# A change to a kernel

A Trainium2 kernel in Tile. Each change is traced through the code before it is run; then its result is given, and at the end why.

## The inputs

From the reference program:

~~~python
D_MODEL = 1024
BATCH = 1
SEQ = 256
DEPTH = 2
CTX_LEN = 256
GRID_W = 64
EPS = 1e-6
CHUNK = 64
CONV_W = 5
S5_WIDTH = D_MODEL // 2
S5_GROUP = 16
S5_GROUPS = S5_WIDTH // S5_GROUP
S5_STATE = 64
GDN_DK = 128
GDN_DV = 128
GDN_WIDTH = D_MODEL // 2
GDN_HEADS = GDN_WIDTH // GDN_DV
GDN_CONV_CH = 2 * GDN_HEADS * GDN_DK + GDN_WIDTH
M2_WIDTH = D_MODEL
M2_HEADDIM = 64
M2_HEADS = M2_WIDTH // M2_HEADDIM
M2_GROUPS = 2
M2_HPG = M2_HEADS // M2_GROUPS
M2_STATE = 128
M2_CONV_CH = M2_WIDTH + 2 * M2_GROUPS * M2_STATE
MIX_WIDTH = S5_WIDTH + GDN_WIDTH + M2_WIDTH
IN_SIZES = (S5_WIDTH, GDN_CONV_CH, GDN_WIDTH, 2 * GDN_HEADS, 2 * GDN_HEADS,
            M2_WIDTH, M2_CONV_CH, 2 * M2_HEADS)
D_IN = sum(IN_SIZES)
D_FF = 256 * ((8 * D_MODEL // 3 + 255) // 256)
N_EXPERTS = 8
TOP_K = 2
F32 = jnp.float32
kernel_name = "hybrid_s5_gdn_ssd_moe_prefix_dit"
~~~

The reference program's inputs, by name, type and shape:

~~~text
x: float32 [1, 256, 1024]
c: float32 [1, 1024]
ctx: float32 [1, 256, 1024]
c_ctx: float32 [1024]
ada_w: float32 [2, 1024, 6144]
ada_b: float32 [2, 6144]
norm1_g: float32 [2, 1024]
norm2_g: float32 [2, 1024]
w_in: float32 [2, 1024, 5168]
w_out: float32 [2, 2048, 1024]
s5_lam_re: float32 [2, 2, 32, 64]
s5_lam_im: float32 [2, 2, 32, 64]
s5_b_re: float32 [2, 2, 32, 64, 16]
s5_b_im: float32 [2, 2, 32, 64, 16]
s5_c_re: float32 [2, 2, 32, 16, 64]
s5_c_im: float32 [2, 2, 32, 16, 64]
s5_log_dt: float32 [2, 2, 32]
s5_d: float32 [2, 512]
s5_w_glu: float32 [2, 512, 512]
gdn_conv_w: float32 [2, 5, 1536]
gdn_a_log: float32 [2, 2, 4]
gdn_dt_bias: float32 [2, 2, 4]
gdn_norm_g: float32 [2, 128]
m2_conv_w: float32 [2, 5, 1536]
m2_conv_b: float32 [2, 1536]
m2_a_log: float32 [2, 2, 16]
m2_dt_bias: float32 [2, 2, 16]
m2_d: float32 [2, 16]
m2_norm_g: float32 [2, 1024]
ffn_w_gate: float32 [1, 1024, 2816]
ffn_w_up: float32 [1, 1024, 2816]
ffn_w_down: float32 [1, 2816, 1024]
moe_router: float32 [1, 1024, 8]
moe_w_gate: float32 [1, 8, 1024, 2816]
moe_w_up: float32 [1, 8, 1024, 2816]
moe_w_down: float32 [1, 8, 2816, 1024]
final_norm_g: float32 [1024]
~~~

## The kernel

This version passes the check below. Parts that the changes do not touch are left out, as marked.

~~~python
from contextlib import ExitStack, contextmanager
from itertools import chain, cycle
import numpy as np
import concourse.bass as bass
import concourse.tile as tile
from concourse import mybir
from concourse._compat import with_exitstack
F32 = mybir.dt.float32
F32R = mybir.dt.float32r
I32 = mybir.dt.int32
AF = mybir.ActivationFunctionType
OP = mybir.AluOpType
# ... lines 13 to 15 left out
KT = 8
T = 512
NC0 = 256
FF = 2816
# ... lines 20 to 22 left out
U0, QKV0, ZG0, ZM0, XBC0 = 0, 512, 2048, 2576, 3600
# ... lines 24 to 31 left out
Q1 = dict(
    pb=1.62, sc=1.5, tl=0.9, th=0.5, nb=7.2, db=1.9, ab1=3.54, ab2=1.86, sb=4.22, u=1.0, st=1.69, qkv=1.0, g0=2.0,
    gd=1.0, gl=1.1, g1=2.0, xb=2.0, m2=3.98, yo0=5.0, yo1=1.6, yo2=5.0, yo3=4.98, parts=10, w=1.4, gdl=3.71, gdo=1.0,
    m2o=4.0, m2g=4.0, qk=1.0, qq=1.0, qv=1.0, sm=0.7, gi1=1.0, gl3=1.1, sg=3.5, qo=(1, 0, 2), gx=0, wr=3, wh=4, wl=4,
    st_=4, yr=2, iv=5, b_in=4, b_xt=3, b_xe=4, b_E=5, mm=(0, 1, 5), px=(2, 3, 4), bg=(6, 7), ad=(7,), so=(6, 5),
    m2b=(0, 1))
Q = [Q0, Q1]
# ... lines 39 to 44 left out
def _cst():
# ... lines 46 to 48 left out
    for b in LEVELS:
        mf = ((r // b) % 2 == 1) & (c // b == r // b - 1)
        out += [mf, mf.T]
# ... lines 52 to 64 left out
def in_tile(c0):
    return c0 // 128 if c0 < ZM0 else 20 + (c0 - ZM0) // 128
def group_order():
    return [par * 16 + 4 * q + j for q in range(4) for par in range(2) for j in range(4)]
class Net:
    def __init__(self, ctx, tc, A, out, dump=None):
        self.tc, self.nc, self.A, self.out, self.dump = tc, tc.nc, A, out, dump or {}
# ... lines 72 to 74 left out
        self.wpool = self.wstack.enter_context(tc.tile_pool(name="wts", bufs=2, side="right"))
        self.dram = ctx.enter_context(tc.tile_pool(name="scr", bufs=1, space=DRAM))
        self.psum = ctx.enter_context(tc.tile_pool(name="psum", bufs=1, space=PSUM))
        self.psum_split(mm=(0, 1), px=(2, 3), bg=(4, 5, 6, 7), ad=(6, 7))
# ... lines 79 to 105 left out
        self.mods = [c.tile([128, 48, 2], F32, name=f"mods{l}") for l in range(2)]
        self.xT = c.tile([128, KT, T], F32, name="xT")
    @contextmanager
    def band(self, b):
        tc, outer = self.tc, self.cur
        if b == outer:
            yield
            return
        self.cur, old = b, tc.cur_priority
        tc.cur_priority = self.bands.get(b, int(b * 100000))
        yield
        self.bands[b] = tc.cur_priority
        self.cur, tc.cur_priority = outer, old
    def pool(self, name, side="left", wait="tile"):
        q = ExitStack()
        return q.enter_context(self.tc.tile_pool(name=name, bufs=1, side=side, reuse_waits=wait)), q
# ... lines 122 to 124 left out
    def psum_split(self, **banks):
        self.turn = {tag: cycle(ids) for tag, ids in banks.items()}
    def ps(self, tag="px"):
        return self.psum.tile([128, 512], F32, name=f"bank{next(self.turn[tag])}")
    def mm(self, *a, **k):
        return self.nc.tensor.matmul(*a, **k)
# ... lines 131 to 144 left out
    def ada(self, l, g, p, bufs, cw):
        nc = self.nc
        W = self.A["ada_w"][l][:, g * 2048:(g + 1) * 2048].rearrange("k (j c) -> k j c", j=4)
        ps = self.ps("ad")
        for c0 in range(0, 512, cw):
            for k in range(KT):
                w = p.tile([128, 4, cw], F32, name="ada", tag="ada", bufs=bufs)
                nc.sync.dma_start(w, W[k * 128:(k + 1) * 128, :, c0:c0 + cw])
                for j in range(4):
                    self.mm(ps[32 * j:32 * j + 32, c0:c0 + cw], self.sc[:, k, :], w[:, j], start=(k == 0), stop=(k == KT - 1),
                            tile_position=(0, 32 * j), skip_group_check=True)
        sb = p.tile([128, 4, cw], F32, name="adasb", tag="ada", bufs=bufs).rearrange("p j c -> p (j c)")[:, :512]
        nc.scalar.activation(sb, ps, AF.Copy)
        pt = self.ps("ad")
        for cb in range(4):
            nc.tensor.transpose(pt[:, cb * 128:(cb + 1) * 128], sb[:, cb * 128:(cb + 1) * 128], self.ident)
        src = pt.rearrange("p (cb j r) -> p j cb r", cb=4, j=4)[:, :, :, 0:2]
        dst = self.mods[l][:, g * 16:(g + 1) * 16, :].rearrange("p (j cb) m -> p j cb m", j=4)
        b = self.prm(l, "adab")[:, g * 16:(g + 1) * 16].rearrange("p (j cb) -> p j cb", j=4)
        for m in range(2):
            nc.vector.tensor_tensor(dst[:, :, :, m], src[:, :, :, m], b, op=OP.add)
    def mod_ab(self, l, which, ks=slice(0, KT)):
        nc, c = self.nc, self.cpool
        if (l, which) not in self.ma:
            self.ma[l, which] = c.tile([128, KT, 2], F32, name=f"ma{l}{which}")
        a = self.ma[l, which]
        g = self.prm(l, "n1g" if which == 0 else "n2g")
        sc = self.mods[l][:, which * 24 + 8:which * 24 + 16, :]
        for m in range(2):
            nc.vector.scalar_tensor_tensor(a[:, ks, m], sc[:, ks, m], 1.0, g[:, ks], op0=OP.add, op1=OP.mult)
        return a, self.mods[l][:, which * 24:which * 24 + 8, :]
    def first_inputs(self, p, pw, hH, hL):
        nc = self.nc
        with self.band(0):
            for k in range(0, KT, 4):
                nc.sync.dma_start(self.xT[:, k:k + 4], self.A["xT"].rearrange("(k p) t -> p k t", p=128)[:, k:k + 4])
        r = self.norm_stats(p, self.xT, 0)
        self.psum_split(ad=(6, 7), u=(2, 3, 4, 5))
        ws = [None] * 4
        pu = [self.ps("u") for j in range(4)]
        for q in range(4):
            ks = slice(2 * q, 2 * q + 2)
            with self.band(0):
                ps = self.ps("ad")
# ... lines 189 to 196 left out
                pt = self.ps("ad")
                nc.tensor.transpose(pt[:, 0:128], sb, self.ident)
                src = pt[:, 0:128].rearrange("p (s t r) -> p s t r", s=2, t=2)
                for m in range(2):
                    nc.vector.tensor_tensor(self.mods[0][:, 0:16, m].rearrange("p (s t) -> p s t", s=2)[:, :, ks],
                                            src[:, :, :, m],
                                            self.prm(0, "adab")[:, 0:16].rearrange("p (s t) -> p s t", s=2)[:, :, ks], op=OP.add)
                ab = self.mod_ab(0, 0, ks)
            with self.band(0.2):
                for k in (2 * q, 2 * q + 1):
                    self.norm_tile(p, self.xT, r, ab, hH, hL, k)
            with self.band(0.4):
                for j in range(4):
                    if ws[j] is None:
                        ws[j] = self.wload(self.A["w_in"][0][in_tile(U0 + 128 * j)], KT, 128, pw if j < 2 else None)
                    self.mm3(pu[j], ws[j], [(hH[:, k], hL[:, k]) for k in range(KT)], q == 0, q == 3, (2 * q, 2 * q + 1))
        self.psum_split(mm=(0, 1), px=(2, 3), bg=(4, 5, 6, 7), ad=(6, 7))
        return pu
    def rsqrt(self, pool, out, v, shape, s=1.0, e=EPS, tiles=None):
        nc = self.nc
        y0, h, t = tiles or [pool.tile(shape, F32, name=f"rs_{x}", tag=f"rs_{x}", bufs=1) for x in "yht"]
        nc.vector.tensor_scalar(h, v, s, e, op0=OP.mult, op1=OP.add)
        nc.scalar.activation(y0, v, AF.Abs_reciprocal_sqrt, scale=s, bias=self.epst[:, 0:1] if e else 0.0)
        nc.vector.tensor_mul(t, y0, y0)
        nc.vector.scalar_tensor_tensor(t, h, -0.5, t, op0=OP.mult, op1=OP.mult)
        nc.vector.scalar_tensor_tensor(out, t, 1.5, y0, op0=OP.add, op1=OP.mult)
    def norm_stats(self, pool, x, early):
        nc, n = self.nc, x.shape[2]
        ps = self.ps("mm")
        with self.band(early):
            acc = pool.tile([128, n], F32, name="nm_a", tag="nm_r")
            nc.scalar.activation(acc, x[:, 0], AF.Square)
            for k in range(1, KT):
                sq = pool.tile([128, n], F32, name="sq", tag="nm_t", bufs=2)
                nc.scalar.activation(sq, x[:, k], AF.Square)
                nc.vector.tensor_tensor(acc, acc, sq, op=OP.add)
            self.mm(ps[:, :n], self.ones, acc, start=True, stop=True)
# ... lines 234 to 246 stand in the diff
                ol = ol.rearrange("p (c r) -> p r c", r=4)
                ti = t.rearrange("p (r c) -> p r c", r=4)
            nc.scalar.activation(oh, ti, AF.Identity, bias=b[:, k, m:m + 1])
            nc.vector.scalar_tensor_tensor(ol, ti, b[:, k, m:m + 1], oh.bitcast(F32), op0=OP.add, op1=OP.subtract)
    def norm_mod(self, pool, ab, hH, hL, perm=False, early=0):
# ... lines 252 to 257 stand in the diff
        p, bh, bl = (keep, 4, 4) if keep else (self.wpool, q["wh"], q["wl"])
        out = []
        for k0 in range(0, nk, 4):
            n = min(4, nk - k0)
            w = self.wpool.tile([128, 512], F32, name="wr", tag="wr", bufs=q["wr"])[:, :n * ncol]
            wH = p.tile([128, 512], F32R, name="wH", bufs=bh)[:, :n * ncol]
            wL = p.tile([128, 512], F32R, name="wL", bufs=bl)[:, :n * ncol]
            with self.band(0 if keep else self.wband):
                nc.sync.dma_start(w, src[:, k0 * ncol:(k0 + n) * ncol])
                nc.scalar.activation(wH, w, AF.Copy)
                nc.vector.tensor_tensor(wL, w, wH.bitcast(F32), op=OP.subtract)
            wH, wL = [x.rearrange("p (k c) -> p k c", k=n) for x in (wH, wL)]
            out += [(wH[:, k, :], wL[:, k, :]) for k in range(n)]
        return out
    def mm3(self, ps, w, h, first, last, tiles=None):
        n = len(w)
        for i in tiles or range(n):
            (a, b), (c, d) = w[i], h[i]
            self.mm(ps, a, c, start=(first and i == 0), stop=False)
            self.mm(ps, a, d, start=False, stop=False)
            self.mm(ps, b, c, start=False, stop=(last and i == n - 1))
    def proj(self, l, c0, ncol, h, t0):
        src = self.A["w48"][l] if c0 is None else self.A["w_in"][l][in_tile(c0)]
        w = self.wload(src, KT, ncol)
        ps = self.ps("mm")
        n = T - t0
        o = t0 - (T - h[0].shape[2])
        self.mm3(ps[:ncol, :n], w,
                 [(h[0][:, k, o:], h[1][:, k, o:]) for k in range(KT)], True, True)
        return ps[:ncol, :n]
    def exp_acc(self, p, out, x, shape):
# ... lines 289 to 295 left out
        nc.vector.tensor_scalar(n, n, MAGIC, None, op0=OP.subtract)
# ... lines 297 to 306 left out
    def s5_tables(self, l, side, lo, hi, U=None, B=None, lam=None):
# ... lines 308 to 312 left out
        LD = d.tile([128, 6, 2, 2, 32], F32, name=f"LD{l}") if lam is None else None
        self.s5t = getattr(self, "s5t", {})
        self.s5t[l] = (GD, KD, VD, LD)
        with tc.tile_pool(name="s5tab", bufs=1, side=side, reuse_waits="tile") as p, self.band(lo):
# ... lines 317 to 327 left out
            nc.vector.tensor_scalar(n, n, MAGIC, None, op0=OP.subtract)
# ... lines 329 to 347 left out
            nc.vector.tensor_scalar(nr, lr, 1.0, None, op0=OP.subtract)
# ... lines 349 to 357 left out
            def cmul(outr, outi, xr, xi, yr, yi, shape):
# ... lines 359 to 363 left out
                nc.vector.tensor_tensor(outr, ta, tb, op=OP.subtract)
                nc.vector.tensor_tensor(outi, tc_, td, op=OP.add)
            if LD is not None:
# ... lines 367 to 378 left out
            if LD is not None:
# ... lines 380 to 388 left out
            for q in range(4):
                bcs.append(p.tile([128, 4, 8, 16], F32, name="bc", bufs=1))
# ... lines 391 to 395 left out
            for q in range(4):
# ... lines 397 to 410 left out
                with self.band(hi):
                    for x in range(2):
                        V = WV[x][:, :, 1]
                        VY = p.tile([128, 8, 8, 16], F32, name="VY", tag="W2", bufs=2)
# ... lines 415 to 421 left out
                    for x in range(2):
                        W = WV[x][:, :, 0]
# ... lines 424 to 431 left out
                    for h in range(2):
                        G = p.tile([128, 4, 2, 128], F32, name="G")
                        for gg in (0, 2):
                            ps = self.ps("bg")
# ... lines 436 to 440 left out
                        if U is None:
# ... lines 442 to 444 left out
                    ps = self.ps("bg")
                    for h in range(2):
                        for x in range(2):
                            for j in range(4):
                                gg = h * 4 + j
                                self.mm(ps[32 * j:32 * j + 32, h * 128:(h + 1) * 128],
                                        w0[x][:, gg].rearrange("p a i -> p (a i)"),
                                        WV[x][:, gg, 1, 0:8, :].rearrange("p k o -> p (k o)"), start=(x == 0), stop=(x == 1),
                                        skip_group_check=True)
                    for h in range(2):
                        for x in range(2):
                            for j in range(4):
                                gg = h * 4 + j
                                c0 = 256 + h * 16
                                self.mm(ps[32 * j:32 * j + 32, c0:c0 + 16],
                                        WV[x][:, gg, 0, 0:2, :].rearrange("p k i -> p (k i)"), WV[x][:, gg, 1, 0, :], start=(x == 0), stop=(x == 1),
                                        skip_group_check=True)
# ... lines 462 to 473 left out
    def s5_inputs(self, p, j, u, U):
        nc = self.nc
        UT = p.tile([64, 8, 8, 16], F32, name="s5UT", bufs=2)
        for sh in range(2):
            ps = self.ps("bg")
            for s in range(4):
                nc.tensor.transpose(ps[0:64, s * 128:(s + 1) * 128], u[:, sh * 4 + s::8], self.ident)
            for qq in range(2):
                src = ps[0:64, :].rearrange("p (s q j i) -> p s q j i", s=4, q=2, j=4)[:, :, qq]
                dst = UT[:, qq * 4:qq * 4 + 4, sh * 4:sh * 4 + 4, :].rearrange("p j s i -> p s j i")
                nc.scalar.activation(dst, src, AF.Copy)
        ps = self.ps("bg")
# ... lines 486 to 490 left out
    def s5_own(self, G, U, B, g0):
        nc = self.nc
        gs = slice(g0, g0 + 4)
        ps = self.ps("bg").rearrange("p (x j c) -> p x j c", x=2, j=4)
        for x in range(2):
            for j in range(4):
                self.mm(ps[:, x, j], G[:, j, x, :], U[:, g0 + j, :], start=True, stop=True, skip_group_check=True)
# ... lines 498 to 501 left out
    def s5_states(self, l, U, B, side):
        nc = self.nc
        GD = self.s5t[l][0]
        pt, qt = self.pool("s5tmp", side)
        for g0 in range(0, 32, 4):
            G = pt.tile([128, 4, 2, 128], F32, name="s5G", bufs=4)
            nc.sync.dma_start(G, GD[:, g0 // 8, g0 % 8:g0 % 8 + 4])
            self.s5_own(G, U, B, g0)
        qt.close()
    def s5_scan(self, l, p, B, lam):
        nc = self.nc
        XD = self.dram.tile([128, 4, 2, 8, 64], F32, name=f"XD{l}")
        def add(e, i0, n):
            d = 1 << e
            for k0 in range(0, n, 8):
                m = min(8, n - k0)
                i = i0 + 2 * d * k0
                dst = B[:, i:min(64, i + 2 * d * m):2 * d]
                src = B[:, i - d:min(64, i - d + 2 * d * m):2 * d]
# ... lines 521 to 527 stand in the diff
        for e in range(6):
            add(e, (2 << e) - 1, 32 >> e)
        for e in range(4, -1, -1):
            add(e, (3 << e) - 1, (32 >> e) - 1)
        bv = B.rearrange("p s x g -> p x g s")
        for q in range(4):
            gs = slice(q * 8, q * 8 + 8)
            for x in range(2):
                X = p.tile([128, 8, 64], F32, name="s5X", tag="s5t", bufs=Q[l]["st_"])
                nc.scalar.activation(X[0:64], bv[0:64, x, gs], AF.Copy)
                nc.scalar.activation(X[64:128, :, 0:32], bv[64:128, x, gs, 31::-1], AF.Copy)
                nc.scalar.activation(X[64:128, :, 32:64], bv[64:128, x, gs, 63:31:-1], AF.Copy)
                nc.sync.dma_start(XD[:, q, x], X)
        return XD
    def s5_out(self, l, uD, UD, XD, yD, t0, side):
        nc = self.nc
        GD, KD, VD, l8 = self.s5t[l]
        n = T - t0
        geD = self.dram.tile([128, 4, T], F32, name=f"geD{l}")
        p, q_ = self.pool("s5o", side)
        for gh in range(2):
            ysb = p.tile([128, 8, 8, 16], F32, name="s5y", bufs=1)
            for q in (2 * gh, 2 * gh + 1):
                gs = slice(q * 8, q * 8 + 8)
                U = p.tile([128, 8, 64], F32, name="s5U", bufs=1)
                nc.sync.dma_start(U, UD[:, gs])
                X = p.tile([128, 2, 8, 64], F32, name="s5X", bufs=1)
# ... lines 555 to 559 left out
                VY = []
                for x in range(2):
                    VY.append(p.tile([128, 8, 128], F32, name="s5V", bufs=2))
                    nc.sync.dma_start(VY[x], VD[:, q, x])
                ps = self.ps("so")
                for j in range(4):
                    for par in range(2):
                        o = ps[64 * par:64 * par + 64, j * 128:(j + 1) * 128]
                        gg = par * 4 + j
                        self.mm(o, U[:, gg, :], DT[:, gg, :], start=True, stop=False, skip_group_check=True)
                        for x in range(2):
                            self.mm(o, X[:, x, gg, :], VY[x][:, gg, :], start=False, stop=(x == 1), skip_group_check=True)
# ... lines 572 to 574 left out
            for par in range(2):
                u.append(p.tile([128, T], F32, name=f"s5u{par}", tag="s5u", bufs=2))
# ... lines 577 to 592 left out
        q_.close()
        with self.band((1 if l == 0 else 11) + Q[l]["sg"]):
            self.s5_gate(l, geD, yD, n, side)
    def s5_gate(self, l, geD, yD, n, side):
        nc = self.nc
        p, q_ = self.pool("s5g", side)
        gH = p.tile([128, 4, n], F32R, name="s5gH")
        gL = p.tile([128, 4, n], F32R, name="s5gL")
        for j in range(4):
# ... lines 602 to 604 left out
            nc.vector.tensor_tensor(gL[:, j], ge, gH[:, j].bitcast(F32), op=OP.subtract)
        for m in range(4):
            ge = p.tile([128, n], F32, name="s5ge", bufs=2)
            nc.sync.dma_start(ge, geD[:, m, 0:n])
            w = self.wload(self.A["s5_w_glu"][l][m], 4, 128)
            ps = self.ps("so")
            self.mm3(ps[:, :n], w,
# ... lines 612 to 616 left out
        q_.close()
    def smalls(self, l, p, tp, h):
        nc = self.nc
        ps = self.proj(l, None, 48, h, 0)
        smT = tp.tile([48, T], F32, name="smT")
# ... lines 622 to 650 left out
        nc.vector.tensor_tensor(laL, la4, laH.bitcast(F32), op=OP.subtract)
# ... lines 652 to 658 left out
        for d in range(2):
            self.mm(pc[:, d * 80:(d + 1) * 80], self.le if d == 0 else self.ge, lav[:, d], start=True, stop=True,
                    skip_group_check=True)
            self.mm(pc[:, 160 + d * 80:160 + (d + 1) * 80], self.gt if d == 0 else self.lt, lav[:, d], start=True,
                    stop=True, skip_group_check=True)
            self.mm(pc[:, 320 + d * 80:320 + (d + 1) * 80], self.ones, lav[:, d], start=True, stop=True,
                    skip_group_check=True)
# ... lines 666 to 673 left out
        ps = self.ps(tag)
# ... lines 675 to 683 left out
    def conv_silu(self, p, ps, w, b, out):
# ... lines 685 to 693 left out
        if b is None:
# ... lines 695 to 700 left out
    def gdn_tok(self, p, tp, src, n, out, ss, t_first, h):
        nc = self.nc
        ps = self.ps()
        nt = n // 128
        for i in range(nt):
            nc.tensor.transpose(ps[:, i * 128:(i + 1) * 128], src[:, i * 128:(i + 1) * 128], self.ident)
        if ss is not None:
# ... lines 708 to 711 left out
        if out is not None:
# ... lines 713 to 731 left out
    def gdn_prep(self, p, tp, kT, qT, bs, sm, t0):
        nc = self.nc
        sh = [128, 4, 128]
        kw, qw = [], {}
# ... lines 736 to 743 left out
        for t in range(4):
            sl = slice(t * 128, (t + 1) * 128)
            W = tp.tile(sh, F32, name="gd_W")
# ... lines 747 to 761 left out
        U, X = [], []
# ... lines 763 to 782 left out
    def gdn(self, l, p, kT, qT, vD, kD, prep, nrm, bs, ks, qss, sm, szD, yD, t0, b0):
        nc = self.nc
        kw, qw, x16 = prep
# ... lines 786 to 799 left out
        def inverses(gr):
            X = {}
# ... lines 802 to 807 left out
            for b in LEVELS:
                Z, W = {}, {}
# ... lines 810 to 820 left out
                for t, d in gr:
                    px = mm4(lambda h: W[t, d][:, h], lambda h: X[t, d][:, h])
# ... lines 823 to 830 left out
        def step(t, d, Y, last):
            sl = slice(t * 128, (t + 1) * 128)
# ... lines 833 to 848 left out
            pw = mm4(lambda h: Y[:, h], lambda h: r[:, h])
            if not last:
                vk = p.tile(sh, F32, name="gd_vk", tag="iv_Q", bufs=2)
                nc.vector.tensor_tensor(vk, v4(pw), col(ks[:, t, d, :]), op=OP.mult)
                pu = mm4(lambda h: ktk[t][:, h], lambda h: vk[:, h])
# ... lines 854 to 881 left out
        def outs(pair):
# ... lines 883 to 892 left out
            c = slice(pair[0] * 128 - t0, (pair[1] + 1) * 128 - t0)
# ... lines 894 to 907 left out
        Y = [inverses(grs[0])]
        with self.band(b0 + Q[l]["gi1"]):
            Y.append(inverses(grs[1]))
        for t in (0, 1):
            with self.band(b0 + Q[l]["gdl"]):
                load(t)
        steps(0)
        with self.band(b0 + Q[l]["gl"]):
            Y.append(inverses(grs[2]))
        steps(1)
        if first == 0:
            with self.band(b0 + Q[l]["gdo"]):
                outs((0, 1))
        with self.band(b0 + Q[l]["gl3"]):
            Y.append(inverses(grs[3]))
        for t in (2, 3):
            with self.band(b0 + Q[l]["gdl"]):
# ... lines 925 to 927 left out
        with self.band(b0 + Q[l]["gdo"]):
            outs((2, 3))
    def m2_decays(self, p, sm, WD, first):
        nc = self.nc
        for h0 in (0, 4, 8, 12):
            for t in range(first, 4):
                W = p.tile([128, 4, 128], F32, name="dq_W", bufs=2)
                self.decay_quad(p, sm, t, h0, W, "bg", 2)
                E = p.tile([128, 4, 128], F32, name="dq_E", bufs=2)
# ... lines 937 to 942 left out
    def m2(self, l, p, g, sm, mD, WD, yD, t0):
# ... lines 944 to 947 left out
        hs = slice(g * 8, g * 8 + 8)
# ... lines 949 to 955 left out
        def states(pair):
            S0, xts, ins, Sin = {}, {}, {}, {}
            for t in pair:
                sl = slice(t * 128, (t + 1) * 128)
                i = ins[t] = p.tile([128, 6, 128], F32, name="m2_in", bufs=Q[l]["b_in"])
                nc.sync.dma_start(i[:, 0:4], mD[:, g, 0:4, sl])
                if t >= first:
                    nc.sync.dma_start(i[:, 4:6], mD[:, g, 8:10, sl])
                else:
                    nc.sync.dma_start(i[:, 4], mD[:, g, 8, sl])
                px = bank()
                for j in range(4):
                    nc.tensor.transpose(px[:, j * 128:(j + 1) * 128], i[:, j], self.ident)
# ... lines 969 to 972 left out
                if t >= first:
                    xts[t] = p.tile(s8, F32, name="m2_xt", bufs=Q[l]["b_xt"])
                    nc.scalar.activation(xts[t], v8(px), AF.Copy)
                for d in range(2):
                    if pair == (2, 3) and t == (3 if d == 0 else 2):
                        continue
                    w = p.tile(s8, F32, name="m2_xe", tag="m2_xe", bufs=Q[l]["b_xe"])
                    nc.vector.tensor_tensor(w, v8(px), hb(sm["dde"][:, d, t, hs]), op=OP.mult)
                    S0[t, d] = (bt, w)
            for step in range(2):
                for d in range(2):
# ... lines 984 to 989 left out
                    pu = bank()
                    self.mm(pu, bt, w.rearrange(fl), start=True, stop=True)
                    if d in S:
                        nc.gpsimd.tensor_tensor(sn, S[d], hb(sm["tot"][:, d, t, hs]), op=OP.mult)
                        nc.vector.tensor_tensor(sn, v8(pu), sn, op=OP.add)
                    else:
                        nc.scalar.activation(sn, v8(pu), AF.Copy)
                    S[d] = sn
            return xts, ins, Sin
        def outs(t, xt, xb, Sin):
# ... lines 1000 to 1003 left out
            for d in range(2):
                s = Sin[t, d]
                if s is None:
# ... lines 1007 to 1009 left out
                v = p.tile(s8, F32, name="m2_yo", tag="m2_xe", bufs=Q[l]["b_xe"])
                nc.vector.tensor_tensor(v, v8(pf), hb(sm["cs"][:, d, t, hs]), op=OP.mult)
                if yo is None:
# ... lines 1013 to 1015 left out
            E = []
            for q in range(2):
                E.append(p.tile([128, 4, 128], F32, name="m2_E", bufs=Q[l]["b_E"]))
# ... lines 1019 to 1022 left out
            for j in range(4):
                o = py[:, j * 128:(j + 1) * 128]
                for u in range(2):
                    h = 2 * j + u
                    self.mm(o[u * 64:(u + 1) * 64], xt[:, h], E[h // 4][:, h % 4], start=(j == 0),
                            stop=(yo is None and j == 3), skip_group_check=True)
            if yo is not None:
                for j in range(4):
                    self.mm(py[:, j * 128:(j + 1) * 128], yo[:, 2 * j:2 * j + 2].rearrange(fl), self.ident,
                            start=False, stop=(j == 3), skip_group_check=True)
# ... lines 1033 to 1035 left out
        def gate(pair, ins):
# ... lines 1037 to 1039 left out
            for i in range(2):
                sl = slice(i * 128, i * 128 + 128)
                nc.gpsimd.tensor_tensor(y[:, :, sl], ins[pair[i]][:, 0:4], y[:, :, sl], op=OP.mult)
# ... lines 1043 to 1054 left out
        def run(pair):
# ... lines 1056 to 1058 left out
            if pair[0] >= first:
                with self.band(b0 + Q[l]["m2o"]):
# ... lines 1061 to 1063 left out
                with self.band(b0 + Q[l]["m2g"]):
                    gate(pair, ins)
        return [run(pair) for pair in ((0, 1), (2, 3))]
    def mixer(self, l):
        nc = self.nc
        t0 = 0 if l == 0 else 256
        n = T - t0
        first = t0 // 128
        sa, sb = ("left", "right") if l == 0 else ("right", "left")
        b0 = 1 if l == 0 else 11
        q_ = Q[l]
        self.wband = b0 + q_["w"]
        yD = self.dram.tile([128, 16, T], F32, name=f"yD{l}")
        szD = self.dram.tile([128, 4, T], F32, name=f"szD{l}")
        vD = self.dram.tile([128, 4, 4, 128], F32, name=f"vD{l}")
        kD = self.dram.tile([128, 4, 4, 128], F32, name=f"kD{l}")
        mD = self.dram.tile([128, 2, 10, T], F32, name=f"mD{l}")
        uD = self.dram.tile([128, 4, T], F32, name=f"uD{l}")
        ph, qh = self.pool("mxh", sb)
        hH = ph.tile([128, KT, T], F32R, name="hH")
        hL = ph.tile([128, KT, T], F32R, name="hL")
        h = (hH, hL)
        with self.band(b0):
            p, q = self.pool("nm", sa)
            if l == 0:
                pw, qw = self.pool("we", sa)
                pus = self.first_inputs(p, pw, hH, hL)
                qw.close()
# ... lines 1092 to 1098 stand in the diff
        pu, qu = self.pool("s5U", sb)
        B = pb.tile([128, 64, 2, 32], F32, name="s5B")
        lam = pb.tile([128, 6, 2, 2, 32], F32, name="s5l")
        U = pu.tile([128, 32, 64], F32, name="s5U")
        pm, qm = self.pool("mxm", sa)
        pg, qg = self.pool("mxg", sa)
        with self.band(b0 + q_["u"]):
# ... lines 1106 to 1112 stand in the diff
                for i in ([j] if l else range(4) if j == 3 else []):
                    self.s5_inputs(p, i, us[i], U)
            nc.sync.dma_start(UD, U)
            nc.gpsimd.memset(B[:, 0], 0.0)
            with self.band(b0 + q_["sm"]):
                sm = self.smalls(l, pm, p, h)
            q.close()
        if l == 0:
            self.s5_tables(0, sb, b0 + q_["tl"], b0 + q_["th"], U, B, lam)
        else:
            with self.band(b0 + q_["st"]):
                nc.sync.dma_start(lam, self.s5t[l][3])
                self.s5_states(l, U, B, sb)
        qu.close()
        with self.band(b0 + q_["sc"]):
            pt, qt = self.pool("s5t", sb)
            XD = self.s5_scan(l, pt, B, lam)
        with self.band(b0 + q_["qkv"]):
            kT, qT = self.xT[:, 0:4], self.xT[:, 4:8, 0:n]
            kss = pm.tile([128, 4, 4], F32, name="kss")
            qss = pm.tile([128, 4, 4], F32, name="qss")
            pc, qc = self.pool("cv", sa)
            gw, mw = (self.prm(l, x).rearrange("p (a b) -> p a b", a=12) for x in ("gcw", "mcw"))
            mb = self.prm(l, "mcb")
            def qkv(j):
                hh = j % 4
                dst = qT[:, hh] if j < 4 else kT[:, hh] if j < 8 else pc.tile([128, T], F32, name="cvo", bufs=2)
                tt = t0 if j < 4 else 0
                ps = self.proj(l, QKV0 + 128 * j, 128, h, tt)
# ... lines 1142 to 1144 left out
                elif j < 8:
                    self.gdn_tok(pg, pc, dst, T, kD, kss, 0, hh)
                else:
                    self.gdn_tok(pg, pc, dst, T, vD, None, 0, hh)
            def gate(j):
                ps = self.proj(l, (ZG0 if j < 4 else ZM0 - 512) + 128 * j, 128, h, t0)
                z = pc.tile([128, T], F32, name="cvo", bufs=2)[:, :n]
                nc.scalar.activation(z, ps, AF.Silu)
                nc.sync.dma_start(szD[:, j, 0:n] if j < 4 else mD[:, j // 4 - 1, 4 + j % 4, t0:], z)
            for i in q_["qo"]:
                with self.band(b0 + q_[("qq", "qk", "qv")[i]]):
# ... lines 1156 to 1158 left out
            p, q = self.pool("gdp", sa)
            with self.band(b0 + q_["pb"]):
                prep = self.gdn_prep(pg, p, kT, qT, sc[1], sm, t0)
            q.close()
        WD = self.dram.tile([128, 4, 16, 128], F32, name=f"WD{l}")
        self.psum_split(mm=q_["mm"], px=q_["px"], bg=q_["bg"], ad=q_["ad"], so=q_["so"], m2=q_["m2b"])
        with self.band(b0 + q_["g0"]):
            for j in range(4):
                gate(j)
        with self.band(b0 + q_["gd"]):
            p, q = self.pool("gd", sb)
            self.gdn(l, p, kT, qT, vD, kD, prep, *sc, qss, sm, szD, yD, t0, b0)
            q.close()
            qt.close()
        with self.band(b0 + q_["db"]):
            p, q = self.pool("dq", sa)
            self.m2_decays(p, sm, WD, first)
            q.close()
        qb.close()
        def xbc(j):
            tt = t0 if j >= 10 else 0
            dst = pc.tile([128, T], F32, name="cvo", bufs=2)[:, :T - tt]
            ps = self.proj(l, XBC0 + 128 * j, 128, h, tt)
# ... lines 1182 to 1184 left out
        if q_["gx"] == 0:
            seq = gs + xs
        elif q_["gx"] == 1:
# ... lines 1188 to 1190 left out
        for f, j in seq:
            with self.band(b0 + q_["g1" if f is gate else "xb"]):
                f(j)
        qc.close()
        qh.close()
        if l == 0:
            pa, qa = self.pool("ad", sb)
            for g in (1, 2):
                with self.band(b0 + q_[f"ab{g}"]):
                    self.ada(l, g, pa, 2, 256)
        with self.band(b0 + q_["sb"]):
            self.s5_out(l, uD, UD, XD, yD, t0, sa)
        with self.band(b0 + q_["m2"]):
            p, q2 = self.pool("m2", sb)
            prev = None
            for run in self.m2(l, p, 0, sm, mD, WD, yD, t0) + self.m2(l, p, 1, sm, mD, WD, yD, t0):
                next(run)
                if prev is not None:
# ... lines 1209 to 1212 left out
        with self.band(b0 + 1):
            if l == 0:
                nc.sync.dma_start(self.xT, self.A["xT"].rearrange("(k p) t -> p k t", p=128))
            else:
                self.xT, self.xacc = self.xT[:, :, 0:256], self.xT[:, :, 256:]
                nc.sync.dma_start(self.xT, xD)
        q2.close()
        if l == 1:
            qg.close()
            qm.close()
        p, q = self.pool("yo", sa)
        for g, part in enumerate(PARTS[q_["parts"]]):
            with self.band(b0 + q_[f"yo{g}"]):
                y = []
                for b in part:
                    y.append(p.tile([128, 2, 4, n], F32R, name="yo", bufs=4))
                    for i in (0, 2):
                        r = p.tile([128, 2, n], F32, name="yr", bufs=q_["yr"])
                        nc.sync.dma_start(r, yD[:, 4 * b + i:4 * b + i + 2, 0:n])
                        nc.scalar.activation(y[-1][:, 0, i:i + 2], r, AF.Copy)
                        nc.vector.tensor_tensor(y[-1][:, 1, i:i + 2], r, y[-1][:, 0, i:i + 2].bitcast(F32), op=OP.subtract)
                self.out_proj(l, part, y, t0)
        q.close()
        if l == 0:
            qa.close()
            qg.close()
            qm.close()
        self.dbg(f"x_mix{l}", self.xT)
    def out_proj(self, l, part, y, t0):
        n = T - t0
        for m in range(8):
            ps = self.ps()
            w = [x for b in part for x in self.wload(self.A["w_out"][l][b][m], 4, 128)]
            self.mm3(ps[:, :n], w, [(v[:, 0, k], v[:, 1, k]) for v in y for k in range(4)], True, True)
            self.residual(l, 16, m, ps, t0, perm=(l == 1))
    def residual(self, l, mod0, m, ps, t0, perm=False):
        for seg in ([1, 0] if t0 == 0 else [0]):
            lo = 0 if seg else 256 - t0
            x = self.xT[:, m, lo:lo + 256]
            s = ps[:, lo:lo + 256]
            if perm:
                s = s.rearrange("p (c r) -> p r c", r=4)
                x = x.rearrange("p (r c) -> p r c", r=4)
            self.nc.vector.scalar_tensor_tensor(x, s, self.mods[l][:, mod0 + m, seg:seg + 1], x, op0=OP.mult, op1=OP.add)
    def ffn(self, l, side, between):
        nc = self.nc
        ph, qh = self.pool("fh", side)
        hH = ph.tile([128, KT, T], F32R, name="fhH")
        hL = ph.tile([128, KT, T], F32R, name="fhL")
        pn, qn = self.pool("nm", side)
        self.norm_mod(pn, self.mod_ab(l, 1), hH, hL, early=R["nb1"])
        qn.close()
        p, q = self.pool("ft", side)
        h = [(hH[:, k], hL[:, k]) for k in range(KT)]
        j0 = 0
        for nj in (6, 5, 6, 5):
            aH = p.tile([128, 6, T], F32R, name="aH")
            aL = p.tile([128, 6, T], F32R, name="aL")
            for j in range(nj):
                pg = []
                for nm in ("ffn_w_gate", "ffn_w_up"):
                    w = self.wload(self.A[nm][j0 + j], 8, 128)
                    ps = self.ps("mm")
                    self.mm3(ps, w, h, True, True)
                    pg.append(ps)
                a = p.tile([128, T], F32, name="fa", bufs=2)
                nc.scalar.activation(a, pg[0], AF.Silu)
# ... lines 1280 to 1285 stand in the diff
                self.mm3(ps, w, [(aH[:, k], aL[:, k]) for k in range(nj)],
                         True, True)
                self.residual(l, 40, m, ps, 0)
# ... lines 1289 to 1294 stand in the diff
    def moe(self, l):
        nc = self.nc
        wp, qw = self.pool("mw")
        pm, qm = self.pool("moe")
        acc = self.xacc
        gs = pm.tile([128, 8], F32, name="gs")
        gate = pm.tile([128, 2, 8], F32, name="gate")
        rk = pm.tile([128, 2, 8], F32, name="rk")
        iota = pm.tile([128, 128], F32, name="iota")
        cnt = pm.tile([128, 1], I32, name="cnt")
        nc.gpsimd.iota(iota, pattern=[[1, 128]], base=0, channel_multiplier=0, allow_small_or_imprecise_dtypes=True)
        rw = pm.tile([128, KT, 8], F32, name="rw")
        nc.sync.dma_start(rw, self.A["moe_router"].rearrange("(k p) e -> p k e", p=128))
        ht = [pm.tile([128, 2, D], F32R, name=f"ht{x}") for x in "HL"]
        pf, qf = self.pool("mf", "right")
        units = self.expert_units(wp, pf)
        ahead = [next(units) for i in range(2)]
        qf.close()
        px = [None, self.pool("mx1", "right")]
        px[0] = self.pool("mx0", "right")
        pa, qa = self.pool("ma", "right")
        Pm = pa.tile([128, 2, 8, 128], F32R, name="Pm")
        ab = self.mod_ab(l, 1)
        finish = self.route(pm, rw, ab, ht, Pm, gate, rk, iota, cnt)
        units = chain(ahead, units)
        xe = {}
        def gather(e):
            run = self.gather(px[e // 2 % 2][0], pa, ab, ht, Pm, e)
# ... lines 1323 to 1328 left out
        for e, c in self.experts(l, units, pa, px[1][0], xe, Pm, gs, gate, acc):
# ... lines 1330 to 1332 left out
        qa.close()
        px[0][1].close()
        last = self.final_tiles(px[1][0], acc)
        self.final(*last)
        self.moe_rest(l, ab, ht, rk, gate, iota, cnt, last)
        px[1][1].close()
        qm.close()
        qw.close()
        self.dbg("x_moe", self.xT)
    def route(self, p, rw, ab, htp, Pm, gate, rk, iota, cnt):
        nc = self.nc
        a, b = [x[:, :, 0:1].to_broadcast([128, KT, 8]) for x in ab]
# ... lines 1345 to 1354 left out
        for k in range(KT):
            for t in range(2):
                x = self.xT[:, k, t * 128:(t + 1) * 128]
                self.mm(pl[:, 8 + t * 8:16 + t * 8], x, ra[:, k, :], start=(k + t == 0), stop=(k == KT - 1),
                        skip_group_check=True)
                nc.tensor.transpose(pts[t][k // 4][:, (k % 4) * 128:(k % 4 + 1) * 128], x, self.ident)
            for j, (k0, k1) in enumerate(((0, 4), (4, 7), (7, 8))):
                if k == k1 - 1:
                    for t in range(2):
                        nc.scalar.activation(self.xacc[:, k0:k1, t * 128:(t + 1) * 128],
                                             pts[t][k // 4][:, k0 % 4 * 128:((k1 - 1) % 4 + 1) * 128].rearrange(
# ... lines 1366 to 1375 left out
        for half in range(2):
            for t in range(2):
                sl = slice(half * 512, half * 512 + 512)
                nc.scalar.activation(htp[0][:, t, sl], pts[t][half], AF.Copy, scale=rn[:, t:t + 1])
        i8 = p.tile([128, 8], F32, name="i8")
        nc.vector.tensor_scalar(i8, iota[:, 0:8], 100.0, None, op0=OP.subtract)
        sh = [128, 2, 8]
        m, oh = [], []
        x = lg
        for r in range(2):
# ... lines 1386 to 1392 left out
            o = p.tile(sh, F32, name=f"oh{r}")
# ... lines 1394 to 1398 left out
            m.append(mx)
            oh.append(o)
        sel = p.tile(sh, F32, name="sel")
        nc.vector.tensor_add(sel, oh[0], oh[1])
        pr = self.ps("rt")
        self.mm(pr[:, 0:16], self.lt, sel.rearrange("p t e -> p (t e)"), start=True, stop=False, skip_group_check=True)
        self.mm(pr[:, 8:16], self.ones, sel[:, 0], start=False, stop=True, skip_group_check=True)
# ... lines 1406 to 1414 left out
        for half in range(2):
            for t in range(2):
                sl = slice(half * 512, half * 512 + 512)
                nc.vector.scalar_tensor_tensor(htp[1][:, t, sl], pts[t][half], rn[:, t:t + 1], htp[0][:, t, sl].bitcast(F32),
                                               op0=OP.mult, op1=OP.subtract)
# ... lines 1420 to 1423 left out
        def finish():
# ... lines 1425 to 1429 left out
            for t in range(2):
                nc.vector.tensor_scalar(g2[:, t], oh[1][:, t], w[:, 1, t:t + 1], None, op0=OP.mult)
                nc.vector.scalar_tensor_tensor(gate[:, t], oh[0][:, t], w[:, 0, t:t + 1], g2[:, t], op0=OP.mult, op1=OP.add)
# ... lines 1433 to 1439 left out
    def gather(self, p, tp, ab, ht, Pm, e):
        nc = self.nc
        xH, xL = [p.tile([128, KT, 2, 128], F32R, name=f"xe{x}", tag=f"xe{x}") for x in "HL"]
        yield xH, xL
        for k in range(0, KT, 2):
            pg = self.ps()
            x = tp.tile([128, 512], F32, name="gx", tag="ea", bufs=3)
            for j in range(2):
                c = slice(j * 256, (j + 1) * 256)
                for part in range(2):
                    for t in range(2):
                        self.mm(pg[:, c], ht[part][:, t, (k + j) * 128:(k + j + 1) * 128],
                                Pm[:, t, e:e + 2].rearrange("p e s -> p (e s)"), start=(part + t == 0),
                                stop=(part + t == 2), skip_group_check=True)
                nc.scalar.activation(x[:, c], pg[:, c], AF.Identity, scale=ab[0][:, k + j, 0:1], bias=ab[1][:, k + j, 0:1])
            oh, ol = [o[:, k:k + 2].rearrange("p k e s -> p (k e s)") for o in (xH, xL)]
            nc.scalar.activation(oh, x, AF.Copy)
            nc.vector.tensor_tensor(ol, x, oh.bitcast(F32), op=OP.subtract)
            yield
    def expert_units(self, wp, pf):
        nc, A = self.nc, self.A
        srcs = []
        pend = []
        for e in range(8):
            for c0 in range(0, FF, 512):
                nc_ = min(512, FF - c0)
# ... lines 1466 to 1475 left out
        def load(src, nk, ncol, p=wp):
            w = p.tile([128, 2048], F32, name="mwr", bufs=ring if p is wp else R["mf"])[:, :nk * ncol]
            if pace:
                nc.gpsimd.tensor_copy(w[:, 0:1], pace.pop(0))
            nc.sync.dma_start(w, src)
            return w
        pace = [self.xT[:, m, i:i + 1] for m, i in PACE]
        raw = [load(*x, wp if i < ring else pf) for i, x in enumerate(srcs[:ahead])]
        for i, (src, nk, ncol) in enumerate(srcs):
            w = raw.pop(0)
            wL = wp.tile([128, 2048], F32R, name="mwL", bufs=2)[:, :nk * ncol]
            wH = wp.tile([128, 2048], F32R, name="mwH", bufs=3)[:, :nk * ncol]
            nc.scalar.activation(wH, w, AF.Copy)
            nc.vector.tensor_tensor(wL, w, wH.bitcast(F32), op=OP.subtract)
            if i + ahead < len(srcs):
                raw.append(load(*srcs[i + ahead]))
            yield wH.rearrange("p (k c) -> p k c", k=nk), wL.rearrange("p (k c) -> p k c", k=nk)
    def experts(self, l, units, p, py, xe, Pm, gs, gate, acc):
        nc = self.nc
        pd = {}
        def down(e, c0, aH, aL, nf):
# ... lines 1497 to 1499 left out
            for half in range(2):
                wH, wL = next(units)
# ... lines 1502 to 1507 left out
        def result(e, pd):
# ... lines 1509 to 1520 left out
            for m2 in range(4):
# ... lines 1522 to 1531 left out
                dst, src = acc[:, m2 * 2:m2 * 2 + 2], ps.rearrange("p (a b) -> p a b", a=2)
# ... lines 1533 to 1540 left out
        for e in range(8):
            xeH, xeL = [x[:, :, e % 2] for x in xe[e - e % 2]]
            pw = self.ps()
# ... lines 1544 to 1546 left out
            for c0 in range(0, FF, 512):
# ... lines 1548 to 1550 left out
                for nm in ("moe_w_gate", "moe_w_up"):
                    ps = self.ps("mm")[:, :nc_]
                    nk = 2048 // nc_
                    for k0 in range(0, KT, nk):
                        wH, wL = next(units)
# ... lines 1556 to 1569 left out
                aH = p.tile([128, 4, 128], F32R, name="eaH", bufs=2)
                aL = p.tile([128, 4, 128], F32R, name="eaL", bufs=2)
# ... lines 1572 to 1582 left out
    def moe_rest(self, l, ab, hts, rk, gate, iota, cnt, last):
        nc, tc, A = self.nc, self.tc, self.A
        n = nc.values_load(cnt[0:1, 0:1], min_val=0, max_val=256)
        with tc.If(n > 128):
            with tc.tile_pool(name="rst", bufs=1) as pc:
# ... lines 1588 to 1591 left out
                with tc.For_i(0, 8, 1) as e:
                    with tc.tile_pool(name="rs2", bufs=1) as p:
# ... lines 1594 to 1655 left out
                        for m2 in range(4):
                            ps = self.ps()
                            for j in range(2):
                                m = m2 * 2 + j
                                self.mm(ps[:, j * 256:(j + 1) * 256], yv[:, m * 128:(m + 1) * 128], PT, start=True, stop=True,
                                        skip_group_check=True)
# ... lines 1662 to 1671 left out
        ps = self.ps("mm")
# ... lines 1673 to 1689 left out
        self.wband = R["ffw"]
        self.psum_split(mm=(0, 1), px=(2, 3, 4), bg=(5, 6, 7), ad=(2, 3))
# ... lines 1692 to 1694 left out
        self.psum_split(mm=(0, 1), px=(2, 3), bg=(4, 5, 6, 7), ad=(6, 7))
# ... lines 1696 to 1703 left out
def host_arrays(I):
    f = np.ascontiguousarray
    A = {}
# ... lines 1707 to 1718 left out
    for l in range(2):
        parts = [fp(I["norm1_g"][l]), fp(I["norm2_g"][l]), fp(I["ada_b"][l])]
# ... lines 1721 to 1729 left out
        pps.append(np.concatenate(parts, axis=1))
# ... lines 1731 to 1747 left out
        A[nm] = ktiles(I[nm][0], 128)
# ... lines 1749 to 1757 left out
        gu.append(np.concatenate([a, b], axis=1))
# ... lines 1759 to 1764 left out
def kernel(**inputs):
# ... lines 1766 to 1769 left out
    A = {}
    for name, a in arrays.items():
        A[name[3:-5]] = nc.dram_tensor(name, a.shape, mybir.dt.from_np(a.dtype), kind="ExternalInput").ap()
# ... lines 1773 to 1777 left out
~~~

## The check

Each version is built for the chip and then run in the instruction-level simulator with its race detector on. The run must end, and the outputs must be finite and agree with the reference within bounds. A version can fail by a data race, a semaphore race, a deadlock, NaN or inf, wrong values, a read of memory that it has not written, or a refusal by the build. The simulator fills memory that was never written with NaN and refuses most reads of bytes that still belong to an earlier tile. Tile gives a tile its slot at its first write; tiles of one tag take their slots in the order in which the code first writes them, while other ready work may be reordered; a deadlock over slots is found when the kernel is built.

## Change 1, to the kernel above

~~~diff
--- before.py
+++ after.py
@@ -234,13 +234,14 @@
         r = pool.tile([128, n], F32, name="nm_r", tag="nm_r", bufs=1)
         self.rsqrt(pool, r, ps[:, :n], [128, n], 1.0 / D)
         return r
-    def norm_tile(self, pool, x, r, ab, hH, hL, k, perm=False):
+    def norm_tile(self, pool, x, r, ab, hH, hL, k, perm=False, parts=(1, 0)):
         nc = self.nc
         a, b = ab
-        for m in (1, 0):
+        for m in parts:
             sl = slice(0, 256) if m else slice(256, 512)
             t = pool.tile([128, 256], F32, name="nm_m", tag="nm_m", bufs=3)
-            nc.vector.scalar_tensor_tensor(t, x[:, k, sl], a[:, k, m:m + 1], r[:, sl], op0=OP.mult, op1=OP.mult)
+            nc.vector.scalar_tensor_tensor(t, x[:, k, sl], a[:, k, m:m + 1], r[:, sl] if len(parts) == 2 else r, op0=OP.mult,
+                                           op1=OP.mult)
             oh, ol, ti = hH[:, k, sl], hL[:, k, sl], t
             if perm and m == 0:
                 oh = oh.rearrange("p (c r) -> p r c", r=4)
@@ -252,6 +253,26 @@
         r = self.norm_stats(pool, self.xT, early)
         for k in range(KT):
             self.norm_tile(pool, self.xT, r, ab, hH, hL, k, perm)
+    def second_inputs(self, p, pw, hH, hL, early):
+        ab = self.mod_ab(1, 0)
+        self.psum_split(mm=(0, 1), u=(2, 3, 4, 5))
+        pu = [self.ps("u") for j in range(4)]
+        ws = [None] * 4
+        for m in (1, 0):
+            sl = slice(0, 256) if m else slice(256, 512)
+            r = self.norm_stats(p, self.xT[:, :, sl], early)
+            for k in range(KT):
+                self.norm_tile(p, self.xT, r, ab, hH, hL, k, True, (m,))
+            for j in range(4):
+                if ws[j] is None:
+                    ws[j] = self.wload(self.A["w_in"][1][in_tile(U0 + 128 * j)], KT, 128, pw if j < 2 else None)
+                for k in range(KT):
+                    a, b = ws[j][k]
+                    self.mm(pu[j][:, sl], a, hH[:, k, sl], start=(k == 0), stop=False, skip_group_check=True)
+                    self.mm(pu[j][:, sl], a, hL[:, k, sl], start=False, stop=False, skip_group_check=True)
+                    self.mm(pu[j][:, sl], b, hH[:, k, sl], start=False, stop=(k == KT - 1), skip_group_check=True)
+        self.psum_split(mm=(0, 1), px=(2, 3), bg=(4, 5, 6, 7), ad=(6, 7))
+        return pu
     def wload(self, src, nk, ncol, keep=None):
         nc = self.nc
         q = Q[0]
@@ -521,7 +542,7 @@
                 t = []
                 for x in range(2):
                     t.append(p.tile([128, 8, 2, 32], F32, name="s5t", bufs=Q[l]["st_"])[:, :m])
-                    nc.vector.tensor_tensor(t[x], src[:, :, ::-1, :] if x else src,
+                    nc.gpsimd.tensor_tensor(t[x], src[:, :, ::-1, :] if x else src,
                                             lam[:, e, x].unsqueeze(1).to_broadcast([128, m, 2, 32]), op=OP.mult)
                 for x in range(2):
                     nc.vector.tensor_tensor(dst, dst, t[x], op=OP.add)
@@ -1092,7 +1113,9 @@
             else:
                 xD = self.dram.tile([128, KT, 256], F32, name="xD")
                 nc.sync.dma_start(xD, self.xT[:, :, 256:])
-                self.norm_mod(p, self.mod_ab(l, 0), hH, hL, perm=True, early=q_["nb"])
+                pw, qw = self.pool("we", sa)
+                pus = self.second_inputs(p, pw, hH, hL, q_["nb"])
+                qw.close()
             q.close()
         UD = self.dram.tile([128, 32, 64], F32, name=f"UD{l}")
         pb, qb = self.pool("mxb", sb)
@@ -1106,7 +1129,7 @@
             p, q = self.pool("smt", sa)
             us = []
             for j in range(4):
-                ps = self.proj(l, U0 + 128 * j, 128, h, 0) if l else pus[j]
+                ps = pus[j]
                 us.append(p.tile([128, T], F32, name="u", bufs=2 if l else 4))
                 nc.scalar.activation(us[j], ps, AF.Copy)
                 nc.sync.dma_start(uD[:, j], us[j])
@@ -1280,6 +1303,8 @@
                 nc.vector.tensor_tensor(a, pg[1], a, op=OP.mult)
                 nc.scalar.activation(aH[:, j], a, AF.Copy)
                 nc.vector.tensor_tensor(aL[:, j], a, aH[:, j].bitcast(F32), op=OP.subtract)
+            if j0 + nj == FF // 128:
+                break
             for m in range(8):
                 ps = self.ps("mm")
                 w = self.wload(self.A["ffn_w_down"][m][:, j0 * 128:(j0 + nj) * 128], nj, 128)
@@ -1289,6 +1314,27 @@
             j0 += nj
             if between:
                 between.pop(0)()
+        pk, qk = self.pool("fk", side)
+        ws = []
+        for m in range(8):
+            wH, wL = [pk.tile([128, nj, 128], F32R, name=f"fk{x}", bufs=8) for x in "HL"]
+            with self.band(self.wband):
+                for k0 in range(0, nj, 4):
+                    n = min(4, nj - k0)
+                    w = self.wpool.tile([128, 512], F32, name="wr", tag="wr", bufs=Q[0]["wr"])[:, :n * 128]
+                    nc.sync.dma_start(w, self.A["ffn_w_down"][m][:, (j0 + k0) * 128:(j0 + k0 + n) * 128])
+                    oh, ol = [x[:, k0:k0 + n].rearrange("p k c -> p (k c)") for x in (wH, wL)]
+                    nc.scalar.activation(oh, w, AF.Copy)
+                    nc.vector.tensor_tensor(ol, w, oh.bitcast(F32), op=OP.subtract)
+            ws.append([(wH[:, k], wL[:, k]) for k in range(nj)])
+        for seg in (1, 0):
+            sl = slice(0, 256) if seg else slice(256, 512)
+            for m in range(8):
+                ps = self.ps("mm")[:, :256]
+                self.mm3(ps, ws[m], [(aH[:, k, sl], aL[:, k, sl]) for k in range(nj)], True, True)
+                x = self.xT[:, m, sl]
+                nc.vector.scalar_tensor_tensor(x, ps, self.mods[l][:, 40 + m, seg:seg + 1], x, op0=OP.mult, op1=OP.add)
+        qk.close()
         q.close()
         qh.close()
         self.dbg(f"x_ffn{l}", self.xT)
~~~

### Trace

1. The hunks in order.
   - `norm_tile` gains `parts` and uses `r` unsliced when a single part is passed.
   - `second_inputs` is new. It takes PSUM banks 0,1 (`mm`) and 2..5 (`u`), weight tiles from `pw` and `wpool`, and writes `hH`/`hL`.
   - In `s5_scan`, one multiply moves from VectorE to GpSimd.
   - `mixer`, l=1: `norm_mod` is replaced by `second_inputs` with a pool `we`.
   - The u loop reads `pus[j]` in both layers.
   - `ffn`: the loop breaks before the last down projection, which is redone afterwards with a pool `fk`, in two column halves.

2. `norm_tile`. In `second_inputs`, `norm_stats(p, self.xT[:, :, sl], early)` has n = 256, so `r` is [128, 256]. With `parts=(m,)` the length is 1 and `r` is used whole against `x[:, k, sl]`, also 256 wide. The other callers keep two parts and `r[:, sl]` of a 512-wide tile. The shapes agree. The tag `nm_r` has one slot, shared by `acc` and `r`: the second half's `acc` waits until the eight tiles of the first half have read `r`, and those need only `nm_m` (3 slots) and `hH`/`hL`. This closes.

3. Accumulation within `pu[j]`. Does the second half's `start=(k == 0)` damage the first half in the same bank? For m=1, columns 0:256 receive 24 matmuls, k = 0..7, the last with `stop`. Then m=0 starts on columns 256:512. The Trainium skill's PSUM page says the first matmul of a group clears the written bits over the whole 2 KiB bank but not the data. The first group has no later matmul, so its sums stay. In columns 256:512, k=0 overwrites and the rest add. The second group is traced later on the same engine and bank, and matmuls complete in program order. This closes.

4. Weights. Each `ws[j]` has two chunks (KT = 8, four per chunk). j=0,1 use `pw` with 4 buffers: 2 x 2 = 4 of each kind. j=2,3 take four `wH` and four `wL` from `wpool`, held through both halves. Their counts are `Q[0]["wh"]` and `Q[0]["wl"]`, which are not printed. `first_inputs` makes the same 2 x 2 chunks with the same call, so the counts likely serve here too. This likely closes.

5. Banks taken by `pu`. `self.psum_split(mm=(0, 1), u=(2, 3, 4, 5))` starts a fresh cycle, so pu[0]=bank2, pu[1]=bank3, pu[2]=bank4, pu[3]=bank5. All four have one buffer (`bufs=1` on the psum pool). They are held until the copy `nc.scalar.activation(us[j], ps, AF.Copy)` reads each one. `second_inputs` ends with `psum_split(mm=(0, 1), px=(2, 3), bg=(4, 5, 6, 7), ad=(6, 7))`, so the next `bg` tile is bank4. Between that call and the u loop the printed lines make no PSUM tile.

6. The u loop, l = 1. The relevant lines are `us.append(p.tile([128, T], F32, name="u", bufs=2 if l else 4))` and `for i in ([j] if l else range(4) if j == 3 else [])`.
   - j=0: us[0] takes u slot 0, copied from bank2. `s5_inputs(p, 0, us[0], U)` runs at once: for sh=0, `ps = self.ps("bg")` is bank4; for sh=1 it is bank5; the last `ps` is bank6.
   - j=1: us[1] takes u slot 1, copied from bank3; its `bg` tiles come next in the cycle (7, 4, 5).
   - j=2: us[2] needs a u slot, and reads pu[2] in bank4.
   - j=3: us[3] likewise, and reads pu[3] in bank5.

7. Question: can the transposes of `s5_inputs(0)` write bank4? `nc.tensor.transpose(ps[0:64, s * 128:(s + 1) * 128], u[:, sh * 4 + s::8], self.ident)` is the first write of the new bank4 tile. The older bank4 tile, pu[2], was written in `second_inputs`, and its last reader is the copy into us[2]. So the transposes wait for that copy.

   Can the copy into us[2] run? It is the first write of us[2] and needs one of two `u` slots. These hold us[0] and us[1]. us[0] is released only after all its readers: the DMA to `uD` and the eight transposes of `s5_inputs(0)`. Those eight write bank4 and bank5. us[1] is read by the transposes of `s5_inputs(1)`, whose `bg` tiles follow in the cycle: bank7 first, then bank4 again for sh=1, which queues behind the bank4 tile of `s5_inputs(0)`. So neither slot frees.

   The circle is: transposes of us[0] -> release of pu[2] (bank4) -> copy into us[2] -> release of a `u` slot -> transposes of us[0]. Reordering cannot help, since tiles of one tag are first written in code order and both waits are over slots.

8. Check against layer 0. There `bufs` is 4 and `s5_inputs` is called only at j == 3, after all four copies, so no bank of `pu` is still needed. Before the change, layer 1 used `self.proj`, whose result sits in `mm` banks 0,1 and is made inside each trip, so banks 4..7 were free. The change switches layer 1 to banks 2..5 but keeps two `u` slots and the per-trip call. The circle stands.

9. `s5_scan`. `t[x]`, `src` (from `B`) and `lam` are all SBUF, so GpSimd may touch them. The reads of `B`, the writes of `t` and the following VectorE adds cross engines, and Tile puts semaphores there. No PSUM operand appears. This closes.

10. `ffn`. nj runs 6,5,6,5, so j0 before the last trip is 17, and 17 + 5 = 22 = FF // 128: the break falls on the fourth trip with j0 = 17, nj = 5. The new loads take chunks of 4 and 1 from column 17*128 on. `w` is sliced to n*128 and `oh` to the same width. Eight tiles of each kind match `bufs=8`. The halves multiply `aH[:, k, sl]` with seg 1 on 0:256 and seg 0 on 256:512, as `residual` does at t0 = 0. `mm3` with n = 5 starts and stops correctly. The break skips the fourth `between.pop(0)()`; the list `between` is in left-out lines, so whether a fourth entry existed cannot be told. Pool `fk` adds 2 x 8 x 5 x 128 x 4 = 40,960 bytes per partition while `ft` and `fh` are open; the total cannot be formed from the printed lines.

11. Weighing. The slot circle of step 7 rests on printed lines only and holds on every schedule: banks 4 and 5 are promised both to the unread `pu[2]`, `pu[3]` and to the transposes that must free the `u` slots. Slot deadlocks are found when the kernel is built, so it is met before any value is computed. The room for `fk` is a lesser, unproved risk of a build refusal. The forecast is a deadlock over slots at the start of layer 1's mixer.

Verdict before the run: it deadlocks (chance of passing: 3 in 100).

### Result

The version deadlocked.

~~~text
DeadlockException: Deadlock detected!
Tile s5G_12123 (needed by I-12124, InstDMACopy from kernel.py::529) is waiting for a slot of tag 's5G' (without tag= or offset=, a tile's tag is its name) of pool 's5tmp' (bufs=4); all of that tag's slots are held by s5G_12067, s5G_12081, s5G_12095, s5G_12109.
Tile u_11913 (needed by I-11914, InstActivation from kernel.py::1134) is waiting for a slot of tag 'u' (without tag= or offset=, a tile's tag is its name) of pool 'smt' (bufs=2); all of that tag's slots are held by u_11855, u_11884.
Tile bank4_11859 (needed by I-11860, InstMatmult from kernel.py::501) is waiting for a slot of tag 'bank4' (without tag= or offset=, a tile's tag is its name) of pool 'psum' (bufs=1); all of that tag's slots are held by bank4_11460.
Tile bank5_11866 (needed by I-11867, InstMatmult from kernel.py::501) is waiting for a slot of tag 'bank5' (without tag= or offset=, a tile's tag is its name) of pool 'psum' (bufs=1); all of that tag's slots are held by bank5_11461.
Tile wH_12601 (needed by I-12604, InstActivation from kernel.py::288) is waiting for a slot of tag 'wH' (without tag= or offset=, a tile's tag is its name) of pool 'wts' (bufs=4); all of that tag's slots are held by wH_12473, wH_12479, wH_12537, wH_12543.
Tile bank1_12484 (needed by I-12485, InstMatmult from kernel.py::130) is waiting for a slot of tag 'bank1' (without tag= or offset=, a tile's tag is its name) of pool 'psum' (bufs=1); all of that tag's slots are held by bank1_12356.
Tile bank0_12548 (needed by I-12549, InstMatmult from kernel.py::130) is waiting for a slot of tag 'bank0' (without tag= or offset=, a tile's tag is its name) of pool 'psum' (bufs=1); all of that tag's slots are held by bank0_12420.
Tile wr_12661 (needed by I-12664, InstDMACopy from kernel.py::287) is waiting for a slot of tag 'wr' (without tag= or offset=, a tile's tag is its name) of pool 'wts' (bufs=3); all of that tag's slots are held by wr_12600, wr_12606, wr_12655.
[cut]
~~~

## Trying a fix

Steps 6 and 7 found this circle: u_11913 waits for u_11855 and u_11884, while bank4_11859 and bank5_11866 wait for bank4_11460 and bank5_11461, that is pu[2] and pu[3]. A repair must give banks 4 and 5 to the first two copied tiles; reordering them needs no space.

~~~diff
--- before.py
+++ after.py
@@ -256,5 +256,5 @@
     def second_inputs(self, p, pw, hH, hL, early):
         ab = self.mod_ab(1, 0)
-        self.psum_split(mm=(0, 1), u=(2, 3, 4, 5))
+        self.psum_split(mm=(0, 1), u=(4, 5, 2, 3))
         pu = [self.ps("u") for j in range(4)]
         ws = [None] * 4
~~~

The copies into us[0] and us[1] find both u slots empty and free banks 4 and 5, so the first transposes can run. They release us[0], and pu[2] and pu[3] then wait in banks 2 and 3, outside the bg cycle. No bytes are added. The px tiles must wait for the later copies, which need none of them. A fourth entry of `between`, in left-out lines, remains the main hidden risk. Chance of passing: 84 in 100.

The patched version passed the check.

The run confirms that the patched order breaks the ring and that the skipped `between` entry, a guess at left-out lines, does not break the check; it was not run on a chip. The patch cures the fault for the check and keeps the change. It gives up early turns of `px` banks 2 and 3. "must give banks 4 and 5" is too strong: four slots in `bufs=2 if l else 4` would likely serve too.

## Why change 1 failed

The deciding rule is in the printed pools and in how Tile gives slots: each bank tag has one slot, a slot is passed on only after the last use of the tile in it, and tiles of one tag are first written in code order. Before the change, `proj` made each result in an `mm` bank inside its own trip, so two `u` slots and a per-trip `s5_inputs` were enough.

On a chip. The build stops while the instructions are being ordered, so no program exists and nothing reaches a chip.

The trace in hindsight. The forecast was right. Step 7 decided it and holds. Step 4 rested on the unprinted `Q[0]["wh"]`; the message gives `wts` tag `wH` bufs=4, and the count for `wL` stays unprinted. Step 6 took the later bank turns from `s5_inputs`, part of which is left out, but for `us[0]` the ring needs only banks 4 and 5 from the printed lines, and the message shows that the other `u` slot was held too. Step 10 left open the room for `fk` (40,960 bytes) and the skipped `between.pop(0)()`. The patched version keeps both and passes, so neither breaks the check.

To carry over. When a producer is changed to leave several results in PSUM banks at once, check whether a later tag's bank cycle reuses those banks before the copies out, and whether the copies' destination slots are freed only by work that needs the same banks.
